# A change to a kernel

A Trainium2 kernel in raw Bass. Each change is traced through the code before it is run; then its result is given, and at the end why.

## The inputs

From the reference program:

~~~python
D_MODEL = 1024
BATCH = 1
SEQ = 512
DEPTH = 1
CHUNK = 64
EPS = 1e-6
A_HEADS = 8
A_HEAD_DIM = 64
A_WIDTH = A_HEADS * A_HEAD_DIM
A_LEFT_CHUNKS = 8
A_MAX_REL = 128
B_HEADS = 8
B_KEY_DIM = 64
B_VAL_DIM = 64
B_KWIDTH = B_HEADS * B_KEY_DIM
B_VWIDTH = B_HEADS * B_VAL_DIM
C_HEADS = 8
C_Q_RANK = 256
C_KV_RANK = 128
C_NOPE = 64
C_ROPE = 32
C_V = 64
C_WIDTH = C_HEADS * C_V
C_QBLOCK = 128
ROPE_BASE = 10000.0
N_BRANCH = 3
BRANCH_WIDTH = 512
D_FF = 4 * D_MODEL
IN_SPLIT_SIZES = (A_WIDTH, A_WIDTH, A_WIDTH,
                  B_KWIDTH, B_KWIDTH, B_VWIDTH, B_VWIDTH,
                  C_Q_RANK, C_KV_RANK, C_ROPE,
                  N_BRANCH * D_MODEL)
IN_COLS = sum(IN_SPLIT_SIZES)
DEPTH_2 = 2
HEAD_DIM = 64
N_FOX_HEADS = D_MODEL // (2 * HEAD_DIM)
N_RET_HEADS = D_MODEL // (2 * HEAD_DIM)
FOX_WIDTH = N_FOX_HEADS * HEAD_DIM
RET_WIDTH = N_RET_HEADS * HEAD_DIM
MIX_WIDTH = FOX_WIDTH + RET_WIDTH
D_FF_2 = -(-8 * D_MODEL // (3 * 128)) * 128
CONV_WIDTH = 3
def setup_inputs(seed=0):
    out = dict(first_inputs(seed))
    for name, value in second_inputs(seed + 1).items():
        if name != "x":
            out[name + "_2"] = value
    return out
def setup_inputs(seed=0):
    import zlib
    import numpy as np
    out = dict(_drawn_inputs(seed))
    spreads = {}
    factors = {'rel_bias': 8.766,
     'mla_q_norm_g': 7.885,
     'mla_kv_norm_g': 6.112,
     'forget_bias_2': 25.696,
     'conv_b_2': 8.0,
     'ple_norm_w_2': 5.489,
     'hgrn_norm_g': 6.527}
    for name, (base, spread) in spreads.items():
        noise = np.random.default_rng([zlib.crc32(name.encode()), seed]).standard_normal(out[name].shape)
        drawn = base * np.exp(spread * noise) if base else spread * noise
        out[name] = __import__('jax').numpy.asarray(drawn.astype(out[name].dtype))
    for name, factor in factors.items():
        out[name] = (out[name] * factor).astype(out[name].dtype)
    return out
~~~

## The kernel

This version passes the check below. Parts that the changes do not touch are left out, as marked.

~~~python
import numpy as np
import concourse.bass as bass
from concourse import mybir
F32 = mybir.dt.float32
F32R = mybir.dt.float32r
U32 = mybir.dt.uint32
I32 = mybir.dt.int32
ALU = mybir.AluOpType
ACT = mybir.ActivationFunctionType
AX = mybir.AxisListType
P = 128
T = 512
D = 1024
KD = D // P
TT = T // P
HEADS = 8
PAIRS = HEADS // 2
# ... lines 18 to 28 left out
QH = NOPE + ROPE
MASKED = -1.0e30
LEVELS = (0, 256, 128, 64, 32, 16, 8, 4, 2, 1)
LOOK = 2
N_A, N_B, N_C, N_UP, N_MERGE, N_O, N_FF = 0, 12, 28, 32, 36, 84, 92
N_BLOCK1 = N_FF + 64
O_FL, O_F, O_R, O_O = 0, 1, 13, 29
O_FFN = (37, 61, 85)
O_GATE, O_PLE = 105, 113
PER_LAYER = 116
# ... lines 39 to 49 left out
def build(nc, dram, out):
# ... lines 51 to 64 left out
    wa = sb("wa", [P, 8, T])
    wb = sb("wb", [P, 8, T])
    wv = sb("wv", [P, TT, T])
    qcur = sb("qcur", [P, 2, T])
    kcur = sb("kcur", [P, 2, T])
    vcur = sb("vcur", [P, TT, P])
    probs = sb("probs", [P, 2, T])
    probs_t = sb("probs_t", [P, 2, T])
    tab = sb("tab", [P, 2, T])
# ... lines 74 to 77 left out
    rstd = sb("rstd", [P, T])
# ... lines 79 to 83 left out
    merged_hi = alias("merged_hi", "wa", [P, KD, T], F32R)
    merged_lo = alias("merged_lo", "wb", [P, KD, T], F32R)
    positions = alias("positions", "vcur", [P, T], I32)
# ... lines 87 to 95 left out
    augq, augk = wb[0:2, 0:2, :], wb[0:2, 2:4, :]
    padded = alias("padded", "tab", [P, T + 2])
    acc = nc.alloc_psum_tensor("acc", [P, 4, T], F32)
    sc = nc.alloc_psum_tensor("sc", [P, 2, T], F32)
# ... lines 100 to 105 stand in the diff
        first = PARAMS[name][0]
        if isinstance(i, int):
            return params[0:rows, first + i:first + i + 1]
        return params[0:rows, bass.ds(i + first, 1)]
    sems, starts = {}, {}
    def S(name, start=0):
        if name not in sems:
            sems[name] = nc.alloc_semaphore(name)
            if start:
                starts[name] = start
        assert starts.get(name, 0) == start, name
        return sems[name]
# ... lines 118 to 121 left out
    lo_done = S("lo_done", 2)
    gemm_done = S("gemm_done", 4)
    acc_free = S("acc_free", 4)
    def high_free(n):
        return n + 1
    def settle(eng):
        eng.sem_inc(passed, 1)
    def panel_done(n):
        return n + 5
    block = nc.Block()
    with block as blk:
# ... lines 133 to 167 left out
        def _(pe):
# ... lines 169 to 174 left out
            def tile_products(dst, slot, unit, width, k_tiles, src, base=0, ready=None, part=None):
                for k in part or range(k_tiles):
                    if ready:
                        pe.wait_ge(ready[0], ready[1] + (k + 1))
                    cut = slice(unit + k * width, unit + (k + 1) * width)
                    last = products(dst, (w_hi[:, slot, cut], w_lo[:, slot, cut]),
                                    (src[0][:, base + k, :], src[1][:, base + k, :]), k == 0, k == k_tiles - 1)
                return last
            act_in, y_in, merged_in = (act_hi, act_lo), (y_hi, y_lo), (merged_hi, merged_lo)
            def gemm(layer, first, count, k_tiles, src, ready=None):
                def one(n, slot, ready):
                    pe.wait_ge(lo_done, n + 3)
                    pe.wait_ge(acc_free, n + 1)
                    tile_products(acc[:, slot, :], slot, 0, P, k_tiles, src, 0, ready).then_inc(gemm_done, 1)
                fours = count // 4 if count >= 8 else 0
                if fours:
                    with pe.Fori(0, fours) as i:
                        for j in range(4):
                            one(layer + i * 4 + (first + j), (first + j) % 4, ready if j == 0 else None)
                for j in range(4 * fours, count):
                    one(layer + (first + j), (first + j) % 4, ready if j == 0 else None)
# ... lines 196 to 240 left out
            def guest_panels(n0, slot0):
                def half(u):
                    n, slot = n0 + u // 2, (slot0 + u // 2) % 4
                    if u % 2 == 0:
                        pe.wait_ge(lo_done, n + 3)
                        pe.wait_ge(acc_free, n + 1)
                        tile_products(acc[:, slot, :], slot, 0, P, KD, act_in, part=range(0, 4))
                    else:
                        tile_products(acc[:, slot, :], slot, 0, P, KD, act_in, part=range(4, KD)).then_inc(gemm_done, 1)
                return half
# ... lines 251 to 263 left out
            def scores_c(u):
                hh, qt, kw = head_scores(u, True)
                return add_mask(u, qt, "mask")
            def scores_f(u):
# ... lines 268 to 271 left out
            def linear_outputs(name, pair, piece):
                pe.wait_ge(S(name + "_st", 1), pair + 2)
                pe.wait_ge(S(name + "_ofree", 1), pair + 1)
                for hh in range(2):
                    rows = slice(HD * hh, HD * hh + HD)
                    for it in range(TT):
                        for jt in range(it + 1):
# ... lines 279 to 287 stand in the diff
                pe.wait_ge(S("a_bias"), p * 16 + 16)
                softmax_pair(p, scores_a, p, guest_panels(p * 4 + N_B, N_B))
            pe.wait_ge(acc_free, N_C + 4)
# ... lines 291 to 296 left out
            with pe.Fori(0, PAIRS) as p:
                pe.wait_ge(S("b_stage"), p + 1)
                pe.wait_ge(S("b_ofree", 1), p + 1)
                transpose_values("b", p, po)
                for v, half in enumerate(LEVELS):
                    if v:
                        pe.wait_ge(S("b_x"), p * 9 + v)
                    for hh in range(2):
# ... lines 305 to 317 left out
                        else:
                            cuts = [(tab[rows, v % 2, t * P:(t + 1) * P], tab[rows, v % 2, t * P:(t + 1) * P], P)
                                    for t in range(TT)]
                        for t, (keys, queries, w) in enumerate(cuts):
# ... lines 322 to 330 stand in the diff
                    last = nc.tensor.matmul(sc[:, first // 2, :], c["ones"], wb[:, k, :],
                                            start=k == first, stop=k == first + count - 1)
                last.then_inc(S("c_sum"), 1)
            pe.wait_ge(S("c_rotin"), 1)
            nc.tensor.matmul(po[:, :], c["rope"], wv[:, 3, :], start=True, stop=True).then_inc(S("c_rot"), 1)
            pe.wait_ge(S("cn_split"), 3)
            for q in range(2):
                n, slot = N_UP + q, (N_UP + q) % 4
                pe.wait_ge(lo_done, n + 3)
                pe.wait_ge(acc_free, n + 4)
                for h in range(4):
                    last = tile_products(acc[0:QH, h, :], slot, h * 2 * QH, QH, 2, y_in, 8)
                last.then_inc(gemm_done, 1)
            n, slot = N_UP + 2, (N_UP + 2) % 4
            pe.wait_ge(lo_done, n + 3)
            pe.wait_ge(acc_free, n + 4)
            for h in range(4):
                last = tile_products(acc[:, h, :], slot, h * P, P, 1, y_in, 10)
            last.then_inc(gemm_done, 1)
            n, slot = N_UP + 3, (N_UP + 3) % 4
            pe.wait_ge(lo_done, n + 3)
            pe.wait_ge(acc_free, n + 4)
            for t in range(TT):
                cut = slice(t * P, (t + 1) * P)
                last = products(acc[:, t, :], (y_hi[:, 10, cut], y_lo[:, 10, cut]),
                                (w_hi[:, slot, 0:512], w_lo[:, slot, 0:512]), True, True)
            last.then_inc(gemm_done, 1)
            for h in range(HEADS):
                pe.wait_ge(S("c_rotin"), 2 + h // 4)
                pe.wait_ge(S("c_rotused"), 1 + h)
# ... lines 361 to 379 stand in the diff
            with pe.Fori(0, 4) as i:
                gemm(i * 16, N_FF, 8, KD, act_in, (S("norm_split"), 8))
                gemm(i * 16, N_FF + 8, 8, KD, y_in, (S("g_split"), i * 8))
            norm(2)
            pe.wait_ge(S("const_loaded"), 64)
            with pe.Fori(0, LAYERS) as l:
                layer = l * PER_LAYER
                normed_gemm(layer, N_BLOCK1 + O_FL, 13, l * 3 + 3, l * 3 + 2)
                with pe.Fori(0, PAIRS) as p:
# ... lines 389 to 404 stand in the diff
                        hh, jt = divmod(u, 4)
                        rows = slice(HD * hh, HD * hh + HD)
                        pe.wait_ge(S("r_sfree", 4), pair * 8 + (u + 1))
                        nc.tensor.matmul(lev_bank[u % 4][:, 0:T - jt * P], kcur[rows, 0, jt * P:(jt + 1) * P],
                                         qcur[rows, 0, jt * P:T], start=True, stop=True).then_inc(S("r_s"), 1)
# ... lines 410 to 417 stand in the diff
                done = 0
                for ch, tiles in enumerate(CHUNKS2):
                    first = N_BLOCK1 + O_FFN[ch]
                    if ch == 0:
                        normed_gemm(layer, first, 2 * tiles, l * 3 + 4, l * 3 + 3)
# ... lines 423 to 428 left out
                for q in range(3):
                    n, slot = layer + (N_BLOCK1 + O_PLE + q), (O_PLE + q) % 4
                    pe.wait_ge(lo_done, n + 3)
                    pe.wait_ge(acc_free, n + 4)
                    for m in range(3 if q < 2 else 2):
                        last = tile_products(acc[:, m, :], slot, m * 2 * P, P, 2, y_in, 8)
                    last.then_inc(gemm_done, 1)
            norm(9)
        @blk.scalar
        def _(act):
# ... lines 439 to 443 left out
            def high(half, full, number):
                act.wait_ge(raw_loaded[number % 2], (half + number // 2) * 16 + 16)
                act.wait_ge(gemm_done, high_free(full + number))
                nc.scalar.copy(w_hi[:, number % 4, :], raw[:, number % 2, :]).then_inc(hi_done, 1)
            def split_ahead(half, full, first, count, body=None):
                fours = count // 4 if count >= 8 else 0
                if fours:
                    with act.Fori(0, fours) as i:
                        for j in range(4):
                            high(half + i * 2, full + i * 4, first + LOOK + j)
                            if body:
                                body(i * 4 + j, j % 2)
                for j in range(4 * fours, count):
                    high(half, full, first + LOOK + j)
                    if body:
                        body(j, j % 2)
            def high_of_tile(name, k, dst, src):
                act.wait_ge(S(name + "_h"), k + 1)
                nc.scalar.copy(dst, src).then_inc(S(name + "_hi"), 1)
            def factor(dst, src, scale, eps):
                nc.scalar.activation(dst, src, ACT.Ln, bias=par(eps), scale=scale)
                act.drain()
                return nc.scalar.activation(dst, dst, ACT.Exp, scale=-0.5)
            def norm_tile(r, k, odd, split=None, gains=None, i0=0):
# ... lines 468 to 473 left out
                if split is not None:
                    nc.scalar.activation(act_hi[:, k, :], x[:, k, :], ACT.Copy,
                                         scale=par(gains, i0 + k)).then_inc(S("norm_hi"), 1)
                act.wait_ge(S("norm_added", 2), r * 8 + k + 1)
                settle(act)
                nc.scalar.activation(probs_t[:, odd, :], x[:, k, :], ACT.Square).then_inc(S("norm_sq"), 1)
            def norm_factor(r):
                act.wait_ge(S("norm_sum"), r + 1)
                factor(rstd[:, :], sc[:, 0, :], 1.0 / D, "eps").then_inc(S("norm_rstd"), 1)
            def norm(r, split=None, gains=None, i0=0):
# ... lines 484 to 490 stand in the diff
                    act.wait_ge(S("soft_max"), unit0 + (u + 1))
                    act.wait_ge(S("soft_t", 2), unit0 + (u + 1))
                    nc.scalar.activation(probs[:, u % 2, 0:kw], sc[:, u % 2, 0:kw], ACT.Exp, bias=neg_max[u % 2],
                                         accum_out=prob_sum[u % 2]).then_inc(S("soft_exp", 2), 1)
                def copy_t(u):
                    kw = (u % 4 + 1) * P
                    act.wait_ge(S("soft_t", 2), unit0 + (u + 3))
                    act.wait_ge(S("soft_pv", 2), unit0 + (u + 1))
                    nc.scalar.copy(probs_t[:, u % 2, 0:kw], pt[:, 0:kw]).then_inc(S("soft_tcopy", 1), 1)
# ... lines 500 to 507 stand in the diff
                        work(u)
            def in_place(func, ready, done, k, tile, **kw):
                act.wait_ge(S(ready), k + 1)
                settle(act)
                nc.scalar.activation(tile, tile, func, **kw).then_inc(S(done), 1)
# ... lines 513 to 518 left out
            with act.Fori(0, PAIRS) as p:
                act.dma_start(tab[:, :, :], dram["bias"][p]).then_inc(S("a_bias"), 16)
                def gates_b(u):
                    tmp = decay_tmp[:, :]
                    if u == 5:
                        act.wait_ge(S("b_z"), p + 1)
                        settle(act)
                        nc.scalar.activation(wa[:, p + 4, :], wb[:, p, :], ACT.Sigmoid, scale=-1.0).then_inc(S("b_key"), 1)
                        nc.scalar.activation(tmp, tmp, ACT.Exp)
                        act.drain()
                        nc.scalar.activation(tmp, tmp, ACT.Ln, bias=par("one")).then_inc(S("b_softplus"), 1)
                    if u == 8:
                        in_place(ACT.Exp, "b_neglog", "b_inv", p, tmp)
                        in_place(ACT.Ln, "b_mixed", "b_mixedlog", p, tmp)
                        in_place(ACT.Silu, "b_g", "b_gsilu", p, wb[:, p + 4, :])
                        nc.scalar.activation(wa[:, p, :], wa[:, p, :], ACT.Silu).then_inc(S("b_qsilu"), 1)
                softmax_pair(p, lambda j: high(p * 2, p * 4, N_B + LOOK + j), gates_b)
            with act.Fori(0, PAIRS) as p:
# ... lines 537 to 554 stand in the diff
            for k in range(3):
                high_of_tile("cn", k, y_hi[:, 8 + k, :], wb[:, k, :])
            for k in range(2):
# ... lines 558 to 571 stand in the diff
                with act.Fori(0, 2) as ii:
                    for j in range(4):
                        high(i * 8 + ii * 2, i * 16 + ii * 4, N_FF + LOOK + j)
                        high_of_tile("g", i * 8 + ii * 4 + j, y_hi[:, ii * 4 + j, :], probs[:, 0, :])
                split_ahead(i * 8, i * 16, N_FF + 8, 8)
            act.dma_start(consts[:, 4:6, :], dram["consts2"]).then_inc(S("const_loaded"), 16)
            norm(2)
            with act.Fori(0, LAYERS) as l:
# ... lines 580 to 585 left out
                act.drain()
                nc.scalar.activation(fl, fl, ACT.Ln, bias=par("one", rows=8)).then_inc(S("f_softplus"), 1)
                act.wait_ge(S("f_cum"), l + 1)
# ... lines 589 to 594 stand in the diff
                    act.dma_start(wb[0:1, 0:2, :], cum_dram[0:1, bass.ds(p * 2, 2), :]).then_inc(S("f_aug"), 16)
                    act.dma_start(wb[1:2, 2:4, :], cum_dram[1:2, bass.ds(p * 2, 2), :]).then_inc(S("f_aug"), 16)
                    def gates_r(u):
# ... lines 598 to 612 stand in the diff
                act.dma_start(wv[:, 0:2, :], dram["p"][l]).then_inc(S("e_loaded"), 16)
                done = 0
                for ch, count in enumerate(CHUNKS2):
                    first = N_BLOCK1 + O_FFN[ch]
                    with act.Fori(0, count // 2) as i:
                        for j in range(4):
                            high(half + i * 2, full + i * 4, first + LOOK + j)
                            if j % 2:
                                act.wait_ge(S("h_conv"), l * FT2 + i * 2 + (done + j // 2 + 1))
# ... lines 622 to 630 left out
                for k in range(2):
                    nc.scalar.copy(y_hi[:, 8 + k, :], wv[:, k, :]).then_inc(S("e_hi"), 1)
# ... lines 633 to 641 left out
        def _(dve):
# ... lines 643 to 653 left out
            def evacuate(layer, first, count, dst_of, signal=None):
                def one(n, slot, i):
                    dve.wait_ge(gemm_done, panel_done(n))
                    v.tensor_tensor(dst_of(i), acc[:, slot, :], rstd[:, :], ALU.mult).then_inc(acc_free, 1)
                    if signal:
                        dve.drain().then_inc(S(signal), 1)
                each(layer, first, count, one)
# ... lines 661 to 672 left out
            def low_of_tile(name, k, src, hi, lo):
                dve.wait_ge(S(name + "_hi"), k + 1)
                v.tensor_tensor(lo, src, hi, ALU.subtract).then_inc(S(name + "_split"), 1)
                dve.drain()
# ... lines 677 to 695 left out
            def split_here(src, tile, done):
                v.tensor_copy(y_hi[:, tile, :], src)
                dve.drain()
                v.tensor_tensor(y_lo[:, tile, :], src, y_hi[:, tile, :], ALU.subtract).then_inc(S(done), 1)
            def stage(name, p, scale=1.0):
                v.tensor_scalar(qcur[:, 0, :], wa[:, p, :], scale, None, ALU.mult)
                v.tensor_copy(kcur[:, 0, :], wa[:, p + 4, :])
                v.tensor_copy(vstage, wv[:, p, :])
                dve.drain().then_inc(S(name + "_stage"), 1)
# ... lines 705 to 707 left out
            def guest(n, slot, dst, signal=None):
                dve.wait_ge(gemm_done, panel_done(n))
                v.tensor_tensor(dst, acc[:, slot, :], rstd[:, :], ALU.mult).then_inc(acc_free, 1)
                dve.drain()
                if signal:
                    dve.nop().then_inc(S(signal), 1)
            def softmax_pair(pair, tile, values=None, work=None):
                unit0 = pair * 8
                def row_max(u):
                    kw = (u % 4 + 1) * P
                    dve.wait_ge(S("soft_s"), unit0 + (u + 1))
                    v.tensor_reduce(neg_max[u % 2], sc[:, u % 2, 0:kw], AX.X, ALU.max,
                                    negate=True).then_inc(S("soft_max"), 1)
                def normalise(u):
                    kw = (u % 4 + 1) * P
                    dve.wait_ge(S("soft_exp", 2), unit0 + (u + 3))
                    v.reciprocal(inv_sum[u % 2], prob_sum[u % 2])
                    dve.drain()
                    v.tensor_scalar(probs[:, u % 2, 0:kw], probs[:, u % 2, 0:kw], inv_sum[u % 2], None,
                                    ALU.mult).then_inc(S("soft_p"), 1)
                for u in range(9):
                    if u < 8:
                        row_max(u)
                    if u == 0 and values is not None:
                        copy_values("soft", values, po[:, :])
                    if u:
                        normalise(u - 1)
                    if work:
                        work(u)
                dve.wait_ge(S("soft_pv", 2), unit0 + 10)
                v.tensor_copy(y_hi[:, tile, :], po[:, :])
                dve.drain()
                v.tensor_tensor(y_lo[:, tile, :], po[:, :], y_hi[:, tile, :], ALU.subtract)
                dve.drain().then_inc(S("soft_ofree", 1), 1)
                dve.nop().then_inc(S("soft_y"), 1)
# ... lines 743 to 799 left out
            with dve.Fori(0, PAIRS) as p:
# ... lines 801 to 824 left out
                def collect(n):
                    h = LEVELS[n]
                    for hh in range(2):
# ... lines 828 to 831 left out
                        if h == 0:
                            ident = c["ident"].rearrange("p (o i) -> p o i", o=1).broadcast_to([P, TT, P])
                            last = v.tensor_tensor(s_diag[:, hh, :, :], tiles, ident, ALU.mult)
                        elif h == 256:
                            last = v.tensor_copy(s_256[:, hh, :, :], bank.rearrange("p (t i) -> p t i", i=256))
                        elif h == 128:
                            last = v.tensor_copy(s_128[:, hh, :, :], tiles[:, 0:2, :])
                        else:
                            mask = masks[:, n - 3, :].bitcast(mybir.dt.uint32).rearrange("p (o i) -> p o i", o=1)
                            last = v.copy_predicated(s_diag[:, hh, :, :], mask.broadcast_to([P, TT, P]), tiles)
                        last.then_inc(S("b_sfree", 4), 1)
# ... lines 843 to 846 left out
                        exponents(n + 1)
                    decayed(n)
                    collect(n - 1)
# ... lines 850 to 862 stand in the diff
            c2 = float(np.round((two_pi - c1) * 2 ** 22) / 2 ** 22)
            c3 = two_pi - c1 - c2
            magic = 1.5 * 2 ** 23
            ang, turn = probs_t[:, 0, :], probs_t[:, 1, :]
            dve.wait_ge(S("pos_loaded"), 16)
# ... lines 868 to 879 left out
            v.tensor_scalar(tab[:, 0, :], ang, pi, -pi, ALU.min, ALU.max).then_inc(S("c_angle"), 1)
            v.tensor_scalar(ang, ang, 0.5 * np.pi, None, ALU.add)
            dve.drain()
            v.tensor_scalar(turn, ang, np.pi, -two_pi, ALU.is_gt, ALU.mult)
            dve.drain()
            v.tensor_tensor(ang, ang, turn, ALU.add)
# ... lines 886 to 892 stand in the diff
                gain = par("q_g", k) if k < 2 else par("kv_g")
                v.scalar_tensor_tensor(wb[:, k, :], wv[:, k, :], gain, probs[:, k // 2, :],
                                       ALU.mult, ALU.mult).then_inc(S("cn_h"), 1)
                low_of_tile("cn", k, wb[:, k, :], y_hi[:, 8 + k, :], y_lo[:, 8 + k, :])
# ... lines 897 to 903 left out
            for q in range(2):
                dve.wait_ge(gemm_done, panel_done(N_UP + q))
                v.tensor_copy(wa[0:QH, 4 * q:4 * q + 4, :], acc[0:QH, :, :]).then_inc(acc_free, 1)
                dve.drain().then_inc(S("c_rotin"), 1)
            dve.wait_ge(gemm_done, panel_done(N_UP + 2))
            by_pair = wb[0:HD, :, :].rearrange("p (h two) t -> p h two t", two=2)
            v.tensor_copy(by_pair[:, :, 0, :], acc[0:HD, :, :])
            v.tensor_copy(by_pair[:, :, 1, :], acc[HD:P, :, :]).then_inc(acc_free, 1)
            dve.wait_ge(gemm_done, panel_done(N_UP + 3))
            v.tensor_copy(wv[:, :, :], acc[:, :, :]).then_inc(acc_free, 1)
            for h in range(HEADS):
                dve.wait_ge(S("c_rot"), 2 + h)
                rotate(wa[0:QH, h, :], QH, sin[0:QH], cos[0:QH]).then_inc(S("c_rotused"), 1)
            dve.drain()
            with dve.Fori(0, PAIRS) as p:
                for b in range(2):
                    v.tensor_scalar(qcur[0:QH, b, :], wa[0:QH, p * 2 + b, :], QH ** -0.5, None, ALU.mult)
# ... lines 921 to 947 stand in the diff
                def relu_squared(n, slot, j):
                    dve.wait_ge(gemm_done, panel_done(n))
                    v.scalar_tensor_tensor(probs[:, 1, :], acc[:, slot, :], 0.0, rstd[:, :],
                                           ALU.max, ALU.mult).then_inc(acc_free, 1)
                    dve.drain()
                    v.tensor_tensor(probs[:, 0, :], probs[:, 1, :], probs[:, 1, :], ALU.mult).then_inc(S("g_h"), 1)
# ... lines 954 to 963 left out
            with dve.Fori(0, LAYERS) as l:
                layer = l * PER_LAYER
                norm(l * 3 + 3, l * 3 + 2, "attn_w", l * KD)
                dve.wait_ge(S("norm_rstd"), l * 3 + 4)
                dve.wait_ge(gemm_done, panel_done(layer + (N_BLOCK1 + O_FL)))
                fz, ft, fneg, fone = (wb[0:8, i, :] for i in (5, 6, 7, 4))
                v.tensor_tensor(fz, acc[0:8, O_FL % 4, :], rstd[0:8, :], ALU.mult).then_inc(acc_free, 1)
# ... lines 971 to 976 left out
                v.scalar_tensor_tensor(fz, fz, 0.0, ft, ALU.min, ALU.subtract)
                dve.drain()
                v.tensor_tensor_scan(ft, fone, fz, 0.0, ALU.mult, ALU.add)
                dve.drain()
# ... lines 981 to 1010 stand in the diff
                        hh, jt = divmod(u, 4)
                        w = T - jt * P
                        dve.wait_ge(S("r_s"), pair * 8 + (u + 1))
                        v.tensor_tensor(s_ret[hh][:, s_off[jt]:s_off[jt] + w], lev_bank[u % 4][:, 0:w],
# ... lines 1015 to 1031 stand in the diff
                v.memset(padded[:, 0:2], 0.0)
                done = 0
                for ch, tiles in enumerate(CHUNKS2):
                    first = N_BLOCK1 + O_FFN[ch]
                    with dve.Fori(0, tiles // 2) as i:
                        for j in range(2):
                            n = layer + i * 4 + (first + 2 * j)
                            slot = (first + 2 * j) % 4
# ... lines 1040 to 1042 left out
                            dve.wait_ge(gemm_done, panel_done(n))
                            v.tensor_tensor(padded[:, 2:T + 2], acc[:, slot, :], rstd[:, :], ALU.mult).then_inc(acc_free, 1)
# ... lines 1045 to 1071 left out
                for q in range(3):
                    dve.wait_ge(gemm_done, panel_done(layer + (N_BLOCK1 + O_PLE + q)))
                    w = 3 if q < 2 else 2
                    gate = wa[:, 3 * q:3 * q + w, :]
# ... lines 1076 to 1098 left out
def constant_arrays():
# ... lines 1100 to 1120 left out
    rotary = np.stack([np.sin(ang.astype(np.float64)), np.cos(ang.astype(np.float64))], 1).astype(np.float32)
# ... lines 1122 to 1130 left out
def feature_panels(w, width=P):
    k, m = w.shape[0] // P, w.shape[1] // width
    return w.reshape(k, P, m, width).transpose(2, 1, 0, 3).reshape(m, P, k * width)
def in_turns(*parts):
    return np.stack(parts, 1).reshape(-1, *parts[0].shape[1:])
# ... lines 1136 to 1139 left out
def lay_out(a):
    arrays, inv_freq = constant_arrays()
# ... lines 1142 to 1144 left out
    aq, ak, av, bq, bf, bi, bg, cq, ckv, ckr, gates = (w[:, s[i]:s[i + 1]] for i in range(11))
    cat = np.concatenate
    fp = feature_panels
    arrays["w_in1"] = cat([fp(aq), fp(ak), fp(av), in_turns(fp(bq), fp(bf), fp(bi), fp(bg)), fp(cq), fp(ckv),
                           fp(padded_columns(ckr, NOPE))])
# ... lines 1150 to 1158 stand in the diff
    layers = {n: [] for n in SEGMENTS2}
    for l in range(LAYERS):
        w = f(a["w_in_2"])[l]
# ... lines 1162 to 1164 left out
        both = np.stack([feature_panels(up[:, :FF2]), feature_panels(up[:, FF2:])], 1)
# ... lines 1166 to 1203 left out
def program(nc, arrays):
    dram = {}
    for n, v in arrays.items():
        dram[n] = nc.dram_tensor("in_" + n, v.shape, mybir.dt.from_np(v.dtype), kind="ExternalInput").ap()
# ... lines 1208 to 1220 left out
    arrays = lay_out(inputs)
# ... lines 1222 to 1225 left out
~~~

## The check

Each version is built for the chip and then run in the instruction-level simulator with its race detector on. The run must end, and the outputs must be finite and agree with the reference within bounds. A version can fail by a data race, a semaphore race, a deadlock, NaN or inf, wrong values, a read of memory that it has not written, or a refusal by the build. The simulator fills memory that was never written with NaN and refuses most reads of bytes that still belong to an earlier tile.

## Change 1, to the kernel above

~~~diff
--- before.py
+++ after.py
@@ -100,6 +100,8 @@
     po = nc.alloc_psum_tensor("po", [P, T], F32)
     pt = nc.alloc_psum_tensor("pt", [P, T], F32)
     vstage = qcur[:, 1, :]
+    mean_bank = [po[:, :], pt[:, :], sc[:, 0, :], sc[:, 1, :]]
+    b_stat = [qcur[:, 0, :], qcur[:, 1, :], kcur[:, 0, :], kcur[:, 1, :]]
     lev_bank = [sc[:, 0, :], sc[:, 1, :], acc[:, 0, :], acc[:, 1, :]]
     cum_dram = nc.dram_tensor("cum_dram", (2, HEADS, T), F32).ap()
     def par(name, i=0, rows=P):
@@ -279,9 +281,9 @@
                             last = nc.tensor.matmul(po[rows, it * P:(it + 1) * P], vcur[:, jt, rows],
                                                     piece(hh, jt, it), start=jt == 0, stop=jt == it)
                 last.then_inc(S(name + "_pv"), 1)
-            def head_mean(ready, done, r, src):
-                pe.wait_ge(S(ready), r + 1)
-                nc.tensor.matmul(pt[:, :], c["head_mean"], src, start=True, stop=True).then_inc(S(done), 1)
+            def head_mean(ready, count, done, p, src):
+                pe.wait_ge(S(ready), count)
+                nc.tensor.matmul(mean_bank[p], c["head_mean"], src, start=True, stop=True).then_inc(S(done), 1)
             normed_gemm(0, N_A, 12, 0, 0)
             with pe.Fori(0, PAIRS) as p:
                 pe.wait_ge(S("soft_stage"), p + 1)
@@ -322,9 +324,11 @@
                             last = nc.tensor.matmul(bank[:, t * w:(t + 1) * w], keys, queries, start=True, stop=True)
                         last.then_inc(S("b_s"), 1)
                 linear_outputs("b", p, hgrn_piece)
-                head_mean("b_sq", "b_mean", p, kcur[:, 1, :])
             pe.wait_ge(S("b_ofree", 1), PAIRS + 1)
-            gemm(0, N_C, 4, KD, act_in)
+            for p in range(PAIRS):
+                gemm(0, N_C + p, 1, KD, act_in)
+                head_mean("b_sq", p + 1, "b_mean", p, b_stat[p])
+            pe.wait_ge(S("b_rstd"), PAIRS)
             for first, count in ((0, 2), (2, 1)):
                 for k in range(first, first + count):
                     pe.wait_ge(S("c_sq"), k + 1)
@@ -361,19 +365,29 @@
                 nc.tensor.matmul(po[0:QH, :], consts[0:QH, CONSTS.index("rope"), 0:QH], wa[0:QH, h, :],
                                  start=True, stop=True).then_inc(S("c_rot"), 1)
             pe.wait_ge(S("c_rotused"), 1 + HEADS)
+            pe.wait_ge(S("b_y"), PAIRS)
             with pe.Fori(0, PAIRS) as p:
+                def merge_ab(u):
+                    n, slot = p * 8 + (N_MERGE + u), (N_MERGE + u) % 4
+                    pe.wait_ge(lo_done, n + 3)
+                    pe.wait_ge(acc_free, n + 1)
+                    if u % 2 == 0:
+                        last = tile_products(acc[:, slot, :], slot, 0, P, KD, act_in)
+                    else:
+                        last = tile_products(acc[:, slot, :], slot, 0, P, 4, y_in, 4 * (u // 2 % 2))
+                    last.then_inc(gemm_done, 1)
                 pe.wait_ge(S("soft_stage"), p + 5)
-                softmax_pair(p + 4, scores_c)
+                softmax_pair(p + 4, scores_c, guest=merge_ab)
             pe.wait_ge(S("soft_y"), 2 * PAIRS)
             with pe.Fori(0, 4) as i:
-                for j in range(12):
-                    n, slot = i * 12 + (N_MERGE + j), (N_MERGE + j) % 4
+                for j in range(4):
+                    n, slot = i * 4 + (N_MERGE + 32 + j), (N_MERGE + j) % 4
                     pe.wait_ge(lo_done, n + 3)
                     pe.wait_ge(acc_free, n + 1)
                     if j % 2 == 0:
                         last = tile_products(acc[:, slot, :], slot, 0, P, KD, act_in)
                     else:
-                        last = tile_products(acc[:, slot, :], slot, 0, P, 4, y_in, 4 * (j // 2 % 3))
+                        last = tile_products(acc[:, slot, :], slot, 0, P, 4, y_in, 8)
                     last.then_inc(gemm_done, 1)
             gemm(0, N_O, 8, KD, merged_in, (S("m_split"), 0))
             norm(1)
@@ -389,16 +403,19 @@
                     pair = l * 4 + p
                     pe.wait_ge(S("soft_stage"), pair + 9)
                     pe.wait_ge(S("f_aug"), pair * 32 + 32)
-                    softmax_pair(pair + 8, scores_f, pair + 4,
-                                 guest_panels(layer + p * 4 + (N_BLOCK1 + O_R), O_R))
+                    halves_r = guest_panels(layer + p * 4 + (N_BLOCK1 + O_R), O_R)
+                    def guest_r(u):
+                        halves_r(u)
+                        if u in (4, 6):
+                            j = u // 2 - 2
+                            pe.wait_ge(S("r_qk"), pair * 2 + (j + 1))
+                            nc.tensor.matmul(acc[:, (O_R + j) % 4, :], c["rope"], wa[:, p + 4 * j, :],
+                                             start=True, stop=True).then_inc(S("r_rot"), 1)
+                    softmax_pair(pair + 8, scores_f, pair + 4, guest_r)
                 pe.wait_ge(acc_free, layer + (N_BLOCK1 + O_O + 4))
-                pe.wait_ge(S("soft_ofree", 1), l * 4 + 13)
                 settle(pe)
                 with pe.Fori(0, PAIRS) as p:
                     pair = l * 4 + p
-                    pe.wait_ge(S("r_ofree", 1), pair + 1)
-                    nc.tensor.matmul(po[:, :], c["rope"], wa[:, p, :], start=True, stop=True).then_inc(S("r_rot"), 1)
-                    nc.tensor.matmul(pt[:, :], c["rope"], wa[:, p + 4, :], start=True, stop=True).then_inc(S("r_rot"), 1)
                     pe.wait_ge(S("r_stage"), pair + 1)
                     transpose_values("r", pair, acc[:, 2, :])
                     for u in range(8):
@@ -410,8 +427,10 @@
                     linear_outputs("r", pair,
                                    lambda hh, jt, it: s_ret[hh][:, s_off[jt] + (it - jt) * P:
                                                                 s_off[jt] + (it - jt + 1) * P])
-                    head_mean("r_o", "r_mean", pair, probs[:, 0, :])
-                    head_mean("r_sq", "r_var", pair, probs_t[:, 0, :])
+                for p in range(PAIRS):
+                    head_mean("r_o", l * 4 + (p + 1), "r_mean", p, wa[:, p, :])
+                for p in range(PAIRS):
+                    head_mean("r_sq", l * 4 + (p + 1), "r_var", p, wb[:, p, :])
                 pe.wait_ge(S("r_y"), l * 4 + 4)
                 settle(pe)
                 gemm(layer, N_BLOCK1 + O_O, 8, KD, y_in)
@@ -484,7 +503,7 @@
                 for k in range(KD):
                     norm_tile(r, k, k % 2, split, gains, i0)
                 norm_factor(r)
-            def softmax_pair(pair, guest=None, work=None):
+            def softmax_pair(pair, guest=None, work=None, every=2):
                 unit0 = pair * 8
                 def expo(u):
                     kw = (u % 4 + 1) * P
@@ -500,8 +519,8 @@
                 for u in range(9):
                     if u < 8:
                         expo(u)
-                        if guest and u % 2 == 0:
-                            guest(u // 2)
+                        if guest and u % every == 0:
+                            guest(u // every)
                     if u >= 1:
                         copy_t(u - 1)
                     if work:
@@ -537,18 +556,18 @@
                 for v in range(1, len(LEVELS)):
                     e = kcur[:, 1, :] if v % 2 else qcur[:, 1, :]
                     in_place(ACT.Exp, "b_d", "b_e", p * 9 + (v - 1), e)
-                act.wait_ge(S("b_pv"), p + 1)
-                act.wait_ge(S("b_st", 1), p + 2)
-                nc.scalar.activation(kcur[:, 1, :], po[:, :], ACT.Square).then_inc(S("b_sq"), 1)
+            act.wait_ge(S("b_ofree", 1), PAIRS + 1)
+            act.dma_start(positions[:, :], dram["positions"].partition_broadcast(P)).then_inc(S("pos_loaded"), 16)
+            for p in range(PAIRS):
+                nc.scalar.activation(b_stat[p], wa[:, p, :], ACT.Square).then_inc(S("b_sq"), 1)
+            for p in range(PAIRS):
+                high(0, 0, N_C + LOOK + p)
                 act.wait_ge(S("b_mean"), p + 1)
-                factor(qcur[:, 1, :], pt[:, :], 1.0, "eps").then_inc(S("b_rstd"), 1)
-            act.dma_start(positions[:, :], dram["positions"].partition_broadcast(P)).then_inc(S("pos_loaded"), 16)
-            split_ahead(0, 0, N_C, 4)
+                factor(b_stat[p], mean_bank[p], 1.0, "eps").then_inc(S("b_rstd"), 1)
             act.wait_ge(S("c_raw"), 3)
             for k in range(3):
                 nc.scalar.activation(wb[:, k, :], wv[:, k, :], ACT.Square).then_inc(S("c_sq"), 1)
             act.wait_ge(S("c_sum"), 1)
-            act.wait_ge(S("b_ofree", 1), PAIRS + 1)
             factor(probs[:, 0, :], sc[:, 0, :], 1.0 / QR, "eps").then_inc(S("c_rstd"), 1)
             act.wait_ge(S("c_sum"), 2)
             factor(probs[:, 1, :], sc[:, 1, :], 1.0 / KVR, "eps").then_inc(S("c_rstd"), 1)
@@ -558,14 +577,17 @@
                 in_place(ACT.Sin, "c_angle", "c_sincos", k, tab[:, k, :])
             split_ahead(0, 0, N_UP, 4)
             with act.Fori(0, PAIRS) as p:
-                softmax_pair(p + 4)
+                def gate_ab(u):
+                    if u % 2:
+                        in_place(ACT.Sigmoid, "m_z", "m_gate", p * 4 + u // 2, tab[:, 0, :])
+                softmax_pair(p + 4, lambda j: high(p * 4, p * 8, N_MERGE + LOOK + j), gate_ab, 1)
             with act.Fori(0, 4) as i:
-                for j in range(12):
-                    high(i * 6, i * 12, N_MERGE + LOOK + j)
+                for j in range(4):
+                    high(i * 2, i * 4, N_MERGE + 32 + LOOK + j)
                     if j % 2 == 0:
-                        in_place(ACT.Sigmoid, "m_z", "m_gate", i * 6 + j // 2, probs[:, j // 2 % 2, :])
-                    if j % 6 == 5:
-                        high_of_tile("m", i * 2 + j // 6, merged_hi[:, i * 2 + j // 6, :], probs_t[:, 1, :])
+                        in_place(ACT.Sigmoid, "m_z", "m_gate", i * 2 + (16 + j // 2), probs[:, j // 2 % 2, :])
+                    else:
+                        high_of_tile("m", i * 2 + j // 2, merged_hi[:, i * 2 + j // 2, :], probs_t[:, 1, :])
             split_ahead(0, 0, N_O, 8, lambda k, odd: norm_tile(1, k, odd, 1, "ffn_g"))
             norm_factor(1)
             with act.Fori(0, 4) as i:
@@ -589,6 +611,7 @@
                 act.dma_start(cum_dram[0], wb[0:8, 6, :]).then_inc(S("cum_stored"), 16)
                 act.dma_start(cum_dram[1], wb[0:8, 7, :]).then_inc(S("cum_stored"), 16)
                 split_ahead(half, full, N_BLOCK1 + O_F, 12)
+                act.dma_start(tab[:, :, :], dram["rotary"]).then_inc(S("rotary_loaded"), 16)
                 act.wait_ge(S("cum_stored"), l * 32 + 32)
                 with act.Fori(0, PAIRS) as p:
                     pair = l * 4 + p
@@ -598,15 +621,18 @@
                         if u == 8:
                             in_place(ACT.Silu, "r_g", "r_gsilu", pair, wb[:, p + 4, :])
                     softmax_pair(pair + 8, lambda j: high(half + p * 2, full + p * 4, N_BLOCK1 + O_R + LOOK + j), gates_r)
-                act.dma_start(wb[:, 0:2, :], dram["rotary"]).then_inc(S("rotary_loaded"), 16)
+                act.wait_ge(S("r_rotused"), l * 8 + 8)
+                settle(act)
                 with act.Fori(0, PAIRS) as p:
                     pair = l * 4 + p
                     act.wait_ge(S("r_st", 1), pair + 1)
                     act.dma_start(tab[:, :, :], dram["decay"][p]).then_inc(S("decay_loaded"), 16)
-                    act.wait_ge(S("r_d"), pair + 1)
-                    nc.scalar.activation(probs_t[:, 0, :], probs[:, 0, :], ACT.Square).then_inc(S("r_sq"), 1)
-                    act.wait_ge(S("r_var"), pair + 1)
-                    factor(probs[:, 1, :], pt[:, :], 1.0, "gn_eps").then_inc(S("r_rstd"), 1)
+                for p in range(PAIRS):
+                    act.wait_ge(S("r_d"), l * 4 + (p + 1))
+                    nc.scalar.activation(wb[:, p, :], wa[:, p, :], ACT.Square).then_inc(S("r_sq"), 1)
+                for p in range(PAIRS):
+                    act.wait_ge(S("r_var"), l * 4 + (p + 1))
+                    factor(wb[:, p, :], mean_bank[p], 1.0, "gn_eps").then_inc(S("r_rstd"), 1)
                 split_ahead(half, full, N_BLOCK1 + O_O, 8,
                             lambda k, odd: norm_tile(l * 3 + 4, k, odd, l * 3 + 3, "ffn_w", l * KD))
                 norm_factor(l * 3 + 4)
@@ -850,13 +876,8 @@
                 dve.drain()
                 collect(len(LEVELS) - 1)
                 dve.drain().then_inc(S("b_st", 1), 1)
-                dve.wait_ge(S("b_rstd"), p + 1)
-                t = probs_t[:, 1, :]
-                v.scalar_tensor_tensor(t, po[:, :], par("hgrn_g"), qcur[:, 1, :], ALU.mult, ALU.mult)
-                dve.drain()
-                v.tensor_tensor(t, t, wb[:, p + 4, :], ALU.mult)
-                dve.drain()
-                split_here(t, p + 4, "b_y")
+                dve.wait_ge(S("b_pv"), p + 1)
+                v.tensor_copy(wa[:, p, :], po[:, :])
                 dve.drain().then_inc(S("b_ofree", 1), 1)
             two_pi = 2.0 * np.pi
             c1 = 6.28125
@@ -886,7 +907,16 @@
             dve.drain()
             v.tensor_scalar(tab[:, 1, :], ang, pi, -pi, ALU.min, ALU.max).then_inc(S("c_angle"), 1)
             sin, cos = tab[:, 0, :], tab[:, 1, :]
-            evacuate(0, N_C, 4, lambda i: wv[:, i, :], "c_raw")
+            for p in range(PAIRS):
+                evacuate(0, N_C + p, 1, lambda i: wv[:, p, :], "c_raw")
+                dve.wait_ge(S("b_rstd"), p + 1)
+                t = wa[:, p, :]
+                v.scalar_tensor_tensor(t, t, par("hgrn_g"), b_stat[p], ALU.mult, ALU.mult)
+                dve.drain()
+                v.tensor_tensor(t, t, wb[:, p + 4, :], ALU.mult)
+                dve.drain()
+                split_here(t, p + 4, "b_y")
+                dve.drain()
             dve.nop().then_inc(S("c_rotin"), 1)
             for k in range(3):
                 dve.wait_ge(S("c_rstd"), 1 + k // 2)
@@ -921,27 +951,37 @@
                     v.tensor_copy(kcur[0:NOPE, b, :], wb[0:NOPE, p * 2 + b, :])
                 v.tensor_copy(vcur[:, :, :], wv[:, :, bass.ds(p * P, P)])
                 dve.drain().then_inc(S("soft_stage"), 1)
-                softmax_pair(p + 4, p + 8)
+                def merge_ab(u):
+                    if not u:
+                        return
+                    j = u - 1
+                    n, slot = p * 8 + (N_MERGE + j), (N_MERGE + j) % 4
+                    gate, term, total = tab[:, 0, :], tab[:, 1, :], wa[:, p * 2 + j // 4, :]
+                    if j % 2 == 0:
+                        guest(n, slot, gate, "m_z")
+                        return
+                    dve.wait_ge(S("m_gate"), p * 4 + (j // 2 + 1))
+                    dve.wait_ge(gemm_done, panel_done(n))
+                    v.tensor_tensor(total if j % 4 == 1 else term, acc[:, slot, :], gate, ALU.mult).then_inc(acc_free, 1)
+                    dve.drain()
+                    if j % 4 == 3:
+                        v.tensor_tensor(total, total, term, ALU.add)
+                        dve.drain()
+                softmax_pair(p + 4, p + 8, work=merge_ab)
             with dve.Fori(0, 4) as i:
-                for b in range(6):
-                    n = i * 12 + (N_MERGE + 2 * b)
-                    gate = probs[:, b % 2, :]
-                    dve.wait_ge(gemm_done, panel_done(n))
-                    v.tensor_tensor(gate, acc[:, (N_MERGE + 2 * b) % 4, :], rstd[:, :], ALU.mult).then_inc(acc_free, 1)
-                    dve.drain().then_inc(S("m_z"), 1)
-                    dve.wait_ge(S("m_gate"), i * 6 + (b + 1))
+                for b in range(2):
+                    m = i * 2 + b
+                    n = i * 4 + (N_MERGE + 32 + 2 * b)
+                    gate = probs[:, b, :]
+                    guest(n, (N_MERGE + 2 * b) % 4, gate, "m_z")
+                    dve.wait_ge(S("m_gate"), m + 17)
                     dve.wait_ge(gemm_done, panel_done(n + 1))
                     total, term = probs_t[:, 1, :], probs_t[:, 0, :]
-                    v.tensor_tensor(total if b % 3 == 0 else term, acc[:, (N_MERGE + 2 * b + 1) % 4, :],
-                                    gate, ALU.mult).then_inc(acc_free, 1)
+                    v.tensor_tensor(term, acc[:, (N_MERGE + 2 * b + 1) % 4, :], gate, ALU.mult).then_inc(acc_free, 1)
                     dve.drain()
-                    if b % 3:
-                        v.tensor_tensor(total, total, term, ALU.add)
-                        dve.drain()
-                    if b % 3 == 2:
-                        m = i * 2 + b // 3
-                        dve.nop().then_inc(S("m_h"), 1)
-                        low_of_tile("m", m, total, merged_hi[:, m, :], merged_lo[:, m, :])
+                    v.tensor_tensor(total, wa[:, m, :], term, ALU.add)
+                    dve.drain().then_inc(S("m_h"), 1)
+                    low_of_tile("m", m, total, merged_hi[:, m, :], merged_lo[:, m, :])
             add_to_x(0, N_O, (1, 1, "ffn_g", 0))
             dve.wait_ge(S("norm_rstd"), 2)
             with dve.Fori(0, 4) as i:
@@ -981,30 +1021,39 @@
                 v.tensor_scalar(fneg, ft, -1.0, None, ALU.mult).then_inc(S("f_cum"), 1)
                 evacuate(layer, N_BLOCK1 + O_F, 8, lambda i: wa[:, i, :])
                 evacuate(layer, N_BLOCK1 + O_F + 8, 4, lambda i: wv[:, i, :])
+                dve.wait_ge(S("rotary_loaded"), l * 16 + 16)
+                settle(dve)
                 dve.drain()
                 with dve.Fori(0, PAIRS) as p:
                     stage("soft", p, HD ** -0.5)
                     def projections_r(u):
                         n = layer + p * 4 + (N_BLOCK1 + O_R)
-                        if u in (2, 4, 6, 8):
+                        dst = (wa[:, p, :], wa[:, p + 4, :], wv[:, p, :], wb[:, p + 4, :])
+                        if u in (2, 4):
                             j = u // 2 - 1
-                            guest(n + j, (O_R + j) % 4, (wa[:, p, :], wa[:, p + 4, :], wv[:, p, :], wb[:, p + 4, :])[j],
-                                  "r_g" if j == 3 else None)
-                    softmax_pair(l * 4 + p + 8, p, l * 4 + p + 4, projections_r)
-                dve.wait_ge(S("rotary_loaded"), l * 16 + 16)
+                            dve.wait_ge(gemm_done, panel_done(n + j))
+                            v.tensor_tensor(dst[j], acc[:, (O_R + j) % 4, :], rstd[:, :], ALU.mult)
+                            dve.drain().then_inc(S("r_qk"), 1)
+                        if u in (5, 7):
+                            j = u // 2 - 2
+                            t, tmp = dst[j], kcur[:, 1, :]
+                            v.tensor_tensor(t, t, tab[:, 1, :], ALU.mult)
+                            dve.wait_ge(S("r_rot"), pair * 2 + (j + 1))
+                            v.tensor_tensor(tmp, acc[:, (O_R + j) % 4, :], tab[:, 0, :], ALU.mult).then_inc(acc_free, 1)
+                            dve.drain()
+                            v.tensor_tensor(t, t, tmp, ALU.add).then_inc(S("r_rotused"), 1)
+                            dve.drain()
+                        if u in (6, 8):
+                            j = u // 2 - 1
+                            guest(n + j, (O_R + j) % 4, dst[j], "r_g" if j == 3 else None)
+                    pair = l * 4 + p
+                    softmax_pair(pair + 8, p, pair + 4, projections_r)
                 dve.wait_ge(S("r_gsilu"), l * 4 + 4)
                 settle(dve)
                 dve.drain()
                 with dve.Fori(0, PAIRS) as p:
                     pair = l * 4 + p
-                    v.tensor_copy(vstage, wv[:, p, :])
-                    for b, (rot, cur) in enumerate(((po, qcur[:, 0, :]), (pt, kcur[:, 0, :]))):
-                        v.tensor_tensor(cur, wa[:, p + 4 * b, :], wb[:, 1, :], ALU.mult)
-                        dve.wait_ge(S("r_rot"), pair * 2 + (b + 1))
-                        v.tensor_tensor(probs_t[:, b, :], rot[:, :], wb[:, 0, :], ALU.mult)
-                        dve.drain()
-                        v.tensor_tensor(cur, cur, probs_t[:, b, :], ALU.add)
-                    dve.drain().then_inc(S("r_stage"), 1)
+                    stage("r", p)
                     copy_values("r", pair, acc[:, 2, :])
                     dve.wait_ge(S("decay_loaded"), pair * 16 + 16)
                     for u in range(8):
@@ -1015,17 +1064,21 @@
                                         tab[:, hh, 0:w], ALU.mult).then_inc(S("r_sfree", 4), 1)
                     dve.drain().then_inc(S("r_st", 1), 1)
                     dve.wait_ge(S("r_pv"), pair + 1)
-                    o = probs[:, 0, :]
-                    v.tensor_copy(o, po[:, :]).then_inc(S("r_o"), 1)
-                    dve.wait_ge(S("r_mean"), pair + 1)
-                    v.tensor_tensor(o, o, pt[:, :], ALU.subtract).then_inc(S("r_d"), 1)
-                    dve.wait_ge(S("r_rstd"), pair + 1)
-                    v.tensor_tensor(o, o, probs[:, 1, :], ALU.mult)
+                    v.tensor_copy(wa[:, p, :], po[:, :])
+                    dve.drain().then_inc(S("r_ofree", 1), 1)
+                    dve.nop().then_inc(S("r_o"), 1)
+                for p in range(PAIRS):
+                    dve.wait_ge(S("r_mean"), l * 4 + (p + 1))
+                    v.tensor_tensor(wa[:, p, :], wa[:, p, :], mean_bank[p], ALU.subtract).then_inc(S("r_d"), 1)
+                for p in range(PAIRS):
+                    o = wa[:, p, :]
+                    dve.wait_ge(S("r_rstd"), l * 4 + (p + 1))
+                    v.tensor_tensor(o, o, wb[:, p, :], ALU.mult)
                     dve.drain()
                     v.tensor_tensor(o, o, wb[:, p + 4, :], ALU.mult)
                     dve.drain()
                     split_here(o, p + 4, "r_y")
-                    dve.drain().then_inc(S("r_ofree", 1), 1)
+                    dve.drain()
                 add_to_x(layer, N_BLOCK1 + O_O, (l * 3 + 4, l * 3 + 3, "ffn_w", l * KD))
                 dve.wait_ge(S("norm_rstd"), l * 3 + 5)
                 settle(dve)
@@ -1150,9 +1203,9 @@
     arrays["w_c_q"] = feature_panels(f(a["mla_w_uq"])[0], QH).reshape(2, 4, P, 2 * QH).transpose(0, 2, 1, 3).reshape(2, P, -1)
     ukv = f(a["mla_w_ukv"])[0].reshape(KVR, HEADS, 2, HD)
     arrays["w_c_kv"] = np.stack([ukv[:, :, 0].reshape(P, 512), ukv[:, :, 1].reshape(P, 512)])
-    gate = feature_panels(gates).reshape(3, KD, P, 1024).transpose(1, 0, 2, 3)
-    branch = np.stack([feature_panels(f(a["w_branch"])[0, b]) for b in range(3)], 1)
-    arrays["w_gate"], arrays["w_branch"] = gate.reshape(24, P, 1024), branch.reshape(24, P, 512)
+    gate = fp(gates).reshape(3, KD, P, 1024)
+    branch = [fp(f(a["w_branch"])[0, b]) for b in range(3)]
+    arrays["w_gate"], arrays["w_branch"] = (cat([in_turns(w[0], w[1]), w[2]]) for w in (gate, branch))
     ff1 = feature_panels(f(a["w_ff1"])[0]).reshape(4, 8, P, 1024)
     ff2 = np.stack([feature_panels(part) for part in f(a["w_ff2"])[0].reshape(4, D, D)])
     arrays["w_rest1"] = cat([feature_panels(f(a["w_out"])[0]), cat([ff1, ff2], 1).reshape(64, P, 1024)])
~~~

### Trace

1. Inventory, in diff order.
 - `mean_bank` = po, pt, sc0, sc1; `b_stat` = the two qcur and two kcur planes.
 - PE `head_mean` takes a count and a bank index. The B means leave the pair loop and interleave with panels N_C..N_C+3.
 - PE `merge_ab` puts 32 merge panels inside the C softmax; the last 16 stay in a `Fori`, four per trip.
 - PE `guest_r` rotates q and k in acc banks during the fox softmax; the po/pt rotations and the `soft_ofree` wait go.
 - PE `r_o`/`r_sq` means move after the retention loop.
 - ACT gets `every`, B squares and factors after the loop, gates in tab[:,0], rotary into tab, batched `r_sq`/`r_rstd`.
 - DVE saves po into wa for B and R; merge totals go in wa; rotation is at u=5 and u=7; normalisation is batched.
 - Host: `w_gate`/`w_branch` become A,B alternating, then C.

2. Host order. `in_turns(w[0], w[1])` gives 16 panels A0,B0,A1,B1,...; `w[2]` adds 8, total 24 as before. `merge_ab` at odd u uses base `4 * (u // 2 % 2)`: u=1 gives 0, u=3 gives 4, u=5 gives 0, u=7 gives 4. DVE total is `wa[:, p * 2 + j // 4, :]`: p=0 gives m 0 and 1, p=3 gives 6 and 7. The C panels use base 8. Orders agree.

3. Weight split in C. ACT calls `high(p * 4, p * 8, N_MERGE + LOOK + j)` for j=0..7. At p=0, j=0 it makes panel 38 (N_MERGE=36); panels 36 and 37 come from `split_ahead(0, 0, N_UP, 4)`, which covers 34..37. p=3, j=7 makes 69; the tail starts at 36+32+2=70 and ends at 85, which is N_O+1. No panel is skipped.

4. B tail. Do the squares overwrite live qcur/kcur? ACT waits `S("b_ofree", 1), PAIRS + 1`, which needs the fourth increment, issued after DVE waited `b_pv` of pair 3 and drained its copy of po. PE is past its reads of qcur, kcur and vcur by then, so the positions DMA into vcur is covered too. PE also waits `b_ofree` PAIRS+1 before the first `head_mean` into po. So DVE's po read of pair 3 precedes the mean of pair 0. The later sc and po writes follow `pe.wait_ge(S("b_rstd"), PAIRS)`. Closed.

5. B interleave, deadlock question. PE p=2 needs panel N_C+2 split, made by ACT at p=0 before its `b_mean` wait; all `b_sq` come earlier. DVE p evacuates N_C+p, then waits `b_rstd` p+1, which depends on PE's mean p only. Every chain runs forward. Before merging, PE waits `b_y` >= 4, covering y tiles 4..7.

6. wa as merge total. Pair p stages heads 2p and 2p+1 to qcur before its softmax, then overwrites wa[2p], wa[2p+1]; later heads stay. In the tail, `merged_hi[:, m, :]` shares wa but is written only after `m_h`, which follows the drained read of wa[:, m]. Closed.

7. Fox rotation. acc_free increments come in order j=0,2,1,3. Could a later panel enter a bank still read? The next pair's panels follow `soft_stage` of that pair, issued after DVE finished u=8, so all four are counted. At u=5, `v.tensor_tensor(t, t, tab[:, 1, :], ...)` overwrites wa before the `r_rot` wait, while PE's rope matmul reads it. DVE has by then passed `soft_s` of score 5; whether PE issues `guest(4)` before score 5 is in left-out lines. The Trainium skill states matmuls complete in program order, so with that issue order it is covered; this stays open but is not needed.

8. tab in fox and retention. ACT loads rotary after the F split; DVE waits `rotary_loaded`. The decay DMA waits `r_rotused` >= l*8+8, two per pair over four pairs. Covered.

9. Retention staging and outputs. Pair p: PE `linear_outputs("r", pair, ...)` waits `r_st` and `r_ofree` pair+1, writes po and increments `r_pv`. DVE waits `r_pv`, runs `v.tensor_copy(wa[:, p, :], po[:, :])`, then `dve.drain().then_inc(S("r_ofree", 1), 1)` and `nop().then_inc(S("r_o"), 1)`. Between pairs, `r_ofree` (start 1) keeps pair p+1's write to po behind the copy of pair p. This is sound inside the loop.

10. After the loop, PE runs `head_mean("r_o", l * 4 + (p + 1), "r_mean", p, wa[:, p, :])`, where p=0 writes `mean_bank[0]`, which is po. Is the last copy of po finished? For l=0, p=0 the wait is `r_o` >= 1. Values: pair 0's copy makes `r_o` 1, pair 1 makes 2, pair 2 makes 3, pair 3 makes 4. PE entered pair 3's `linear_outputs` only with `r_ofree` >= 4, and the three increments behind that value are each followed at once by an `r_o` increment. So the threshold 1 has long been met when PE finishes pair 3.

11. Nothing else stands between: the next PE instruction after pair 3's po matmuls is the mean matmul with `start=True` into the whole po bank. Meanwhile DVE, released by `r_pv`, is just starting the copy of pair 3 from po. The required order would be `r_o` >= 4 or `r_ofree` >= 5; PE tests neither before this write. The B branch has that wait; here it is missing. PE writes and DVE reads one bank with no order, and the Trainium skill states that a TensorE write and a VectorE read on the same bank and quadrant collide.

12. The remaining means: p=1 uses pt, p=2 and p=3 use sc0 and sc1, whose last readers precede `r_st`. The `r_var` matmuls reuse each bank after `r_sq`, which follows `r_d`. No second fault there.

13. Weighing: the unordered po accesses exist on every schedule, in the first layer of the second block, after the earlier sections whose waits closed. The point of step 7 is only possible, and is a race as well. A race report on po is forecast, before wrong values are compared.

Verdict before the run: it fails with a data race (chance of passing: 4 in 100).

### Result

The version failed with a data race.

~~~text
PsumBankConflict: PSUM bank conflict (core 0): DVE READ(po) and the earlier PE WRITE(po) both use PSUM bank 6, partitions 0-31, and nothing orders them: the earlier instruction is PE instruction #5437 and engine DVE is only synchronized with PE instructions through #5436.
Prior Instruction I-2710 :  PE Matmult wait:S[r_o]>=R[PE_tmp_2707] out=[dt.float32@po_set:[[512, 128], [1, 512]]] in=[dt.float32@wa_set:[[4096, 128], [1, 512]], dt.float32@consts_set+384:[[768, 128], [1, 128]]] start_tensor_calc=True stop_tensor_calc=True tile_size=(128, 128) tile_position=(0, 0)  update:S[r_mean]++1
Current Instruction I-8244 : DVE TensorCopy wait:S[r_pv]>=R[DVE_tmp_8199] out=[dt.float32@wa_set:R[DVE_tmp_8182][[4096, 128], [1, 512]]] in=[dt.float32@po_set:[[512, 128], [1, 512]]] 
~~~

## Trying a fix

Steps 10 and 11 found this fault. I-2710, the PE Matmult waiting on `r_o`, is `head_mean` for p=0 into `po`; I-8244 is the DVE copy of pair 3, released by `r_pv`. DVE is synchronized only through PE #5436, so matmul #5437 is unordered. A wait for `r_ofree` of l*4+5 must precede it.

~~~diff
--- before.py
+++ after.py
@@ -428,4 +428,5 @@
                                    lambda hh, jt, it: s_ret[hh][:, s_off[jt] + (it - jt) * P:
                                                                 s_off[jt] + (it - jt + 1) * P])
+                pe.wait_ge(S("r_ofree", 1), l * 4 + 5)
                 for p in range(PAIRS):
                     head_mean("r_o", l * 4 + (p + 1), "r_mean", p, wa[:, p, :])
~~~

`r_ofree` starts at 1 and gains four per layer, so l*4+5 is reached only after the drained copy of pair 3. That copy depends on `r_pv`, which PE has already issued, so no deadlock arises. `pt` and the `sc` banks are already free, and the next layer's increments need later PE work. The remaining risk is a hidden fault in the batched normalisation, the second layer or the numerical values; the traced orders there look sound. Chance of passing: 88 in 100.

The patched version passed the check.

The run confirms that the two accesses to `po` are now ordered, and that neither the batched normalisation nor the second layer hid a fault the check finds; the patched version was not run on a chip. The patch cures the fault and gives up no part of the change. What goes is the overlap with the last copy: unsafe for the first mean, which writes `po`, while the second and third means, which write other banks, now wait behind it too. "must precede it" is too strong: waiting for `r_o` >= l*4+4 would also do.

## Why change 1 failed

The deciding rule, from the message and the Trainium skill's page "PSUM — Partial Sum Buffer", is that two engines on one bank and quadrant must be ordered. Before the change the means wrote pt, and a pair's po products came behind the `r_ofree` of the pair before.

A chip would be harmed if the accesses meet: that page gives `PSUM_COLLISION` and wrong reads, and a mean that lands first destroys the last pair's output. Chip behaviour was not run.

The trace in hindsight. The forecast was right. Steps 10 and 11 decided it, and they hold.

Step 5 says that `b_rstd` depends on PE's mean p only, which is too narrow. ACT reaches that mean's factor only after `high(0, 0, N_C + LOOK + p)`, with its waits for `raw_loaded` and `gemm_done`. The `gemm_done` wait asks only for panels up to N_C + p - 2, which PE multiplies earlier, so it closes no cycle.

Step 7 rested on left-out lines: it left open whether `guest(4)` is issued before score 5. The failing run had passed the first layer's rotations before it stopped at po, and its message does not mention them. The patched version keeps the same `v.tensor_tensor(t, t, tab[:, 1, :], ALU.mult)` ahead of the `r_rot` wait, and the checker accepted it there; a chip was not run.

To carry over. When per-iteration matmuls move out of a loop and are given the loop's own PSUM bank, check that the first one to write that bank is ordered after the last iteration's finished read of it. The semaphore count that its own input needs may be reached before that read.
